# A change to a kernel

A Trainium2 kernel in Tile. Each change is traced through the code before it is run; then its result is given, and at the end why.

## The inputs

From the reference program:

~~~python
D_MODEL = 1024
BATCH = 1
SEQ = 512
DEPTH = 2
D_FF = 2816
GDN_HEADS = 8
GDN_DK = 128
GDN_DV = 128
CONV_K = 4
CHUNK = 64
MLA_HEADS = 8
Q_LORA = 384
KV_LORA = 256
QK_NOPE = 128
QK_ROPE = 64
V_HEAD = 128
ROPE_THETA = 10000.0
Q_BLOCK = 128
EPS = 1e-6
N_MOD = 9
GDN_QK = GDN_HEADS * GDN_DK
GDN_V = GDN_HEADS * GDN_DV
GDN_CONV_C = 2 * GDN_QK + GDN_V
MLA_QK = QK_NOPE + QK_ROPE
IN_SIZES = (GDN_CONV_C, GDN_V, GDN_HEADS, GDN_HEADS, Q_LORA, KV_LORA, QK_ROPE, D_MODEL, D_MODEL)
N_IN = GDN_CONV_C + GDN_V + 2 * GDN_HEADS + Q_LORA + KV_LORA + QK_ROPE + 2 * D_MODEL
kernel_name = 'hybrid_gdn_mla_macaron_adaln'
~~~

The reference program's inputs, by name, type and shape:

~~~text
x: float32 [1, 512, 1024]
c: float32 [1, 1024]
positions: int32 [1, 512]
ada_w: float32 [2, 1024, 9216]
ada_b: float32 [2, 9216]
norm_ffn1: float32 [2, 1024]
ffn1_w1: float32 [2, 1024, 2816]
ffn1_w3: float32 [2, 1024, 2816]
ffn1_w2: float32 [2, 2816, 1024]
norm_mix: float32 [2, 1024]
w_in: float32 [2, 1024, 6864]
gdn_conv: float32 [2, 4, 3072]
gdn_a_log: float32 [2, 8]
gdn_dt_bias: float32 [2, 8]
gdn_out_gain: float32 [2, 128]
mla_q_lat_gain: float32 [2, 384]
mla_kv_lat_gain: float32 [2, 256]
mla_w_q_up: float32 [2, 384, 1536]
mla_w_kv_up: float32 [2, 256, 2048]
mla_q_norm: float32 [2, 192]
mla_k_norm: float32 [2, 192]
w_branch_a: float32 [2, 1024, 1024]
w_branch_b: float32 [2, 1024, 1024]
w_out: float32 [2, 1024, 1024]
norm_ffn2: float32 [2, 1024]
ffn2_w1: float32 [2, 1024, 2816]
ffn2_w3: float32 [2, 1024, 2816]
ffn2_w2: float32 [2, 2816, 1024]
~~~

## The kernel

This version passes the check below. Parts that the changes do not touch are left out, as marked.

~~~python
import math
from contextlib import ExitStack
import concourse.bass as bass
import concourse.tile as tile
from concourse import mybir
from concourse._compat import with_exitstack
F32 = mybir.dt.float32
F32R = mybir.dt.float32r
I32 = mybir.dt.int32
AF = mybir.ActivationFunctionType
ALU = mybir.AluOpType
AX = mybir.AxisListType
P = 128
SEQ = 512
D = 1024
KT = D // P
NT = SEQ // P
DEPTH = 2
DFF = 2816
FT = DFF // P
THIRDS = ((0, 8), (8, 16), (16, 22))
HEADS = 8
NI = HEADS * NT
QL = 3
KL = 2
NOPE = 128
ROPE = 64
QK = NOPE + ROPE
PAIRS = HEADS // 2
EPS = 1e-6
NEG = -1e30
HALVES = ((0, 256), (256, 512))
FULL = ((0, 512),)
FILL_INVERT = (12, 12, 12, 12, 12, 12, 12, 8, 8, 8)
FILL_DELTA = ((0, 2, 2), (2, 2, 2), (2, 2, 2), (2, 2, 2))
FILL_ATTEND = (0, 0, 0, 0, 0, 5, 5, 5)
FILL_ATTEND_LAST = (2,) * 8
NORM_AT = (1, 3)
BEGIN = "kkkwwwwwwkwkkkk"
BEGIN_PE = (1, 2)
WQ, WK, WV, WZ, WLAT, WMISC, WGA, WGB = 0, 8, 16, 24, 32, 37, 38, 46
N_WIN = 54
V_NORM, V_ADAB, V_CONV, V_OG, V_QLG, V_KVG, V_QN, V_KN, V_ALOG, V_DTB, V_QPE, V_KPE = (
    0, 24, 96, 192, 193, 196, 198, 199, 200, 208, 216, 280)
N_VEC = 344
C_ID, C_NEG, C_NEGT, C_INVF = 0, 128, 256, 384
N_CONST = 416
BUFS = {
    "raw": 2, "wlo": 3, "whi": 3, "hhi": 1, "hlo": 1, "A": 2, "O": 8, "M": 1, "L": 5, "c3": 5, "cv": 3, "g": 7,
    "s1": 6, "vec": 2, "mod": 2, "nr": 4, "nv": 4, "sc4": 2, "ssq": 2, "sso": 2, "som": 2, "s2": 2, "mx": 4, "smx": 4,
    "ss": 2, "scl": 2, "rk": 2, "acc": 3, "sm": 2, "sc": 2, "po": 1,
}
ALIGN = {"hhi": 2048, "hlo": 2048, "A": 2048, "kph": 256, "c3": 256, "L": 512, "O": 256, "whi": 256, "wlo": 256}
class Trunk:
    def __init__(self, ctx, tc, aps):
        self.tc = tc
        self.nc = tc.nc
        self.ap = aps
        self.sb = ctx.enter_context(tc.tile_pool(name="sb", bufs=1))
        self.ps = ctx.enter_context(tc.tile_pool(name="ps", bufs=1, space=bass.MemoryType.PSUM))
        self.count = 0
        self.pin = False
        self.units, self.body, self.ahead = [], None, None
        self.queue = []
    def order(self, i):
        return self.tc.keep_in_program_order(i)
    def mm(self, *a, **k):
        i = self.nc.tensor.matmul(*a, **k)
        if self.pin:
            self.tc.keep_in_program_order(i)
    def tr(self, *a, **k):
        i = self.nc.tensor.transpose(*a, **k)
        if self.pin:
            self.tc.keep_in_program_order(i)
    def t(self, tag, shape, dt=F32):
        self.count += 1
        return self.sb.tile(list(shape), dt, tag=tag, name=f"{tag}_{self.count}", bufs=BUFS.get(tag, 1),
                            align_bytes=ALIGN.get(tag))
    def p(self, tag, shape=(P, SEQ)):
        self.count += 1
        return self.ps.tile(list(shape), F32, tag=tag, name=f"{tag}_{self.count}", bufs=BUFS[tag])
    def slab(self, src, n, place=None):
        nc = self.nc
        raw = self.t("raw", [P, 1024])
        hi, lo = place or (self.t("whi", [P, 1024], F32R), self.t("wlo", [P, 1024], F32R))
        nc.sync.dma_start(raw[:, :n], src)
        for a in range(0, n, 512):
            s = slice(a, min(a + 512, n))
            nc.scalar.copy(hi[:, s], raw[:, s])
            nc.vector.tensor_sub(lo[:, s], raw[:, s], hi[:, s].bitcast(F32))
        return hi, lo
    def mm3(self, out, w, x, start, stop):
        nc = self.nc
        self.mm(out, w[0], x[0], start=start, stop=False)
        self.mm(out, w[0], x[1], start=False, stop=False)
        self.mm(out, w[1], x[0], start=False, stop=stop)
    def split(self, hi, lo, src, scale=None):
        nc = self.nc
        if scale is None:
            nc.scalar.copy(hi, src)
            nc.vector.tensor_sub(lo, src, hi.bitcast(F32))
        else:
            nc.scalar.activation(hi, src, AF.Identity, scale=scale)
            nc.vector.scalar_tensor_tensor(lo, src, scale, hi.bitcast(F32), ALU.mult, ALU.subtract)
    def proj(self, out, w, acts, cols=(0, 512), ks=None):
        a, b = cols
        n = len(acts)
        for k in range(n) if ks is None else ks:
            xh, xl = acts[k]
            ws = slice(k * P, (k + 1) * P)
            self.mm3(out[:, a:b], (w[0][:, ws], w[1][:, ws]), (xh[:, a:b], xl[:, a:b]), k == 0, k == n - 1)
    def proj_steps(self, out, w, acts):
        for k in range(len(acts)):
            self.proj(out, w, acts, ks=(k,))
            yield
    def run_unit(self, unit):
        load, body = unit
        for _ in body(load()):
            pass
    def fill(self, n):
        for _ in range(n):
            while True:
                if self.body is None:
                    if not self.units:
                        return
                    load, body = self.units.pop(0)
                    self.body = body(self.ahead or load())
                    self.ahead = self.units[0][0]() if self.units else None
                if next(self.body, 0) != 0:
                    break
                self.body = None
    def fill_all(self):
        while self.units or self.body:
            self.fill(1)
    def hacts(self):
        return [(self.hhi[:, k, :], self.hlo[:, k, :]) for k in range(KT)]
    def setup(self):
        nc = self.nc
        self.one = self.t("ones", [P, 1])
        nc.vector.memset(self.one, 1.0)
        self.ones = self.one[:].to_broadcast([P, P])
        self.x = self.t("M", [P, KT, SEQ])
        self.condb = self.t("L", [P, D])
# ... lines 144 to 146 left out
        nc.sync.dma_start(ct, self.ap["c"])
        nc.sync.dma_start(self.condb, self.ap["crow"].to_broadcast([P, D]))
        self.cond = self.t("cond", [P, KT])
        self.const = self.t("const", [P, N_CONST])
        self.ident = self.const[:, C_ID:C_ID + P]
        self.neg = self.const[:, C_NEG:C_NEG + P]
        self.negt = self.const[:, C_NEGT:C_NEGT + P]
        nc.sync.dma_start(self.ident, self.ap["consts"][:, C_ID:C_ID + P])
        return ct
    def setup_late(self):
        nc = self.nc
        nc.sync.dma_start(self.const[:, P:], self.ap["consts"][:, P:])
        upper = self.t("s1", [P, P])
        nc.sync.dma_start(upper, self.ap["upper"])
        self.upper = self.t("upper", [P, P], F32R)
        nc.vector.tensor_copy(self.upper, upper)
    def rope_tables(self):
        nc = self.nc
        half = ROPE // 2
        n = NT * half
        pi_ = self.t("pos_i", [P, NT], I32)
# ... lines 168 to 195 left out
    def layer_vectors(self, l):
        nc = self.nc
        vec = self.t("vec", [P, N_VEC])
        nc.sync.dma_start(vec, self.ap["vec"][l])
        mod = self.t("mod", [P, 72])
        return vec, mod
    def ada_block(self, l, j, i, mod):
        raw = self.t("L", [P, D])
        self.nc.sync.dma_start(raw, self.ap["ada_w"][l, j, i])
        o = j * KT + i
        self.order(self.nc.vector.scalar_tensor_tensor(raw, raw, 1.0, self.condb, ALU.mult, ALU.mult,
                                                       accum_out=mod[:, o:o + 1]))
    def ada_block_pe(self, i, out):
        raw = self.t("L", [P, KT, P])
        self.nc.sync.dma_start(raw, self.ap["ada_s"][i])
        for k in range(KT):
            self.mm(out, raw[:, k, :], self.cond[:, k:k + 1], start=k == 0, stop=k == KT - 1)
    def ada_chunk(self, l, j, vec, mod):
        def step(i):
            self.ada_block(l, j, i, mod)
            if i == KT - 1:
                o = j * KT
                self.nc.vector.tensor_add(mod[:, o:o + KT], mod[:, o:o + KT], vec[:, V_ADAB + o:V_ADAB + o + KT])
        return [lambda i=i: step(i) for i in range(KT)]
    def tick(self, n=1):
        for _ in range(n):
            if self.queue:
                self.queue.pop(0)()
    def drain(self):
        while self.queue:
            self.queue.pop(0)()
    def set_gain(self, j, vec, mod):
        gain = self.t(f"gain{j}", [P, KT])
        o = (3 * j + 1) * KT
        self.nc.vector.scalar_tensor_tensor(gain, mod[:, o:o + KT], 1.0,
                                            vec[:, V_NORM + j * KT:V_NORM + (j + 1) * KT], ALU.add, ALU.mult)
        return gain
    def set_gate(self, j, mod):
        gate = self.t(f"gate{j}", [P, KT])
        self.nc.vector.tensor_scalar(gate, mod[:, (3 * j + 2) * KT:(3 * j + 3) * KT], 0.5, 0.5, ALU.mult, ALU.add)
        return gate
    def norm_square(self, k, cols):
        nc = self.nc
        a, b = cols
        if k == 0:
            if a == 0:
                self.ss = self.t("g", [P, SEQ])
            nc.scalar.activation(self.ss[:, a:b], self.x[:, k, a:b], AF.Square)
        else:
            sq = self.t("g", [P, SEQ])
            nc.scalar.activation(sq[:, a:b], self.x[:, k, a:b], AF.Square)
            nc.vector.tensor_add(self.ss[:, a:b], self.ss[:, a:b], sq[:, a:b])
    def rsqrt(self, out, a, table=True):
        nc = self.nc
        n = out.shape[-1]
        if table:
            nc.scalar.activation(out, a, AF.Sqrt)
            nc.vector.reciprocal(out, out)
        else:
            nc.vector.tensor_scalar(out.bitcast(I32), a.bitcast(I32), -0.5, float(0x5F3759DF), ALU.mult, ALU.add)
        t = self.t("nr", [P, NI])[:, :n]
        for _ in range(1 if table else 3):
            nc.vector.scalar_tensor_tensor(t, out, -0.5, out, ALU.mult, ALU.mult)
            nc.vector.tensor_mul(t, t, a)
            nc.vector.scalar_tensor_tensor(out, t, 1.5, out, ALU.add, ALU.mult)
    def norm_scale(self, cols):
        nc = self.nc
        a, b = cols
        n = (b - a) // P
        ps = self.p("sm", [P, n, P])
        for i in range(n):
            self.mm(ps[:, i, 0:1], self.ss[:, a + i * P:a + (i + 1) * P], self.one, start=True, stop=True)
        var, rn = self.t("nv", [P, NT])[:, :n], self.t("nv", [P, NT])[:, :n]
        nc.vector.tensor_scalar(var, ps[:, :, 0], 1.0 / D, EPS, ALU.mult, ALU.add)
        self.rsqrt(rn, var, True)
        yield
        rb = self.p("po", [P, n, P])
        for i in range(n):
            self.mm(rb[:, i, :], rn[:, i:i + 1].to_broadcast([P, P]), self.ident, start=True, stop=True)
        yield rb[:].rearrange("p t c -> p (t c)")
    def norm(self, j, gain, mod, cols):
        scale = self.norm_scale(cols)
        for _ in range(2):
            self.pin = cols[0] == 0
            rb = next(scale)
            self.pin = False
            if rb is None:
                yield
        self.norm_apply(j, gain, mod, cols, rb)
    def norm_apply(self, j, gain, mod, cols, rb):
        nc = self.nc
        a, b = cols
        if a == 0:
            self.hhi = self.t("hhi", [P, KT, SEQ], F32R)
            self.hlo = self.t("hlo", [P, KT, SEQ], F32R)
        for k in range(KT):
            h = self.t("g", [P, SEQ])
            sh = mod[:, 3 * j * KT + k:3 * j * KT + k + 1]
            hi, lo = self.hhi[:, k, a:b], self.hlo[:, k, a:b]
            nc.vector.scalar_tensor_tensor(h[:, a:b], self.x[:, k, a:b], gain[:, k:k + 1], rb, ALU.mult, ALU.mult)
            nc.scalar.activation(hi, h[:, a:b], AF.Identity, bias=sh)
            if k % 4 == 1:
                nc.scalar.activation(h[:, a:b], h[:, a:b], AF.Identity, bias=sh)
                nc.gpsimd.tensor_sub(lo, h[:, a:b], hi.bitcast(F32))
            else:
                nc.vector.scalar_tensor_tensor(lo, h[:, a:b], sh, hi.bitcast(F32), ALU.add, ALU.subtract)
    def residual(self, m, ps, gate, cols):
        a, b = cols
        self.nc.vector.scalar_tensor_tensor(self.x[:, m, a:b], ps[:, a:b], gate[:, m:m + 1], self.x[:, m, a:b],
                                            ALU.mult, ALU.add)
    def close(self, get, acts, gate, finish, spare=(), ahead=None):
        late = KT - len(spare)
        for m in range(late):
# ... lines 309 to 311 left out
            self.residual(m, ps, gate, FULL[0])
            if finish is not None:
                finish(m, FULL[0])
            self.tick()
        ws = [get(m, place) for m, place in zip(range(late, KT), spare)]
        if ahead is not None:
            ahead()
        self.tick(len(ws))
        norms = []
        for (a, b), tag in zip(HALVES if ws else (), ("acc", "sc")):
            for m, s in zip(range(late, KT), ws):
# ... lines 323 to 325 left out
                norm = finish(m, (a, b))
                if norms and m - late in NORM_AT:
                    next(norms[0], None)
                if norm is not None:
                    norms.append(norm)
        for norm in norms:
            for _ in norm:
                pass
    def ffn_early(self, l, w):
        return [self.slab(self.ap[f"{w}_{n}"][l, m].rearrange("p k c -> p (k c)"), 1024)
                for n, m in (("w1", 0), ("w3", 0), ("w1", 1))]
    def ffn(self, l, w, gate, finish, early, ahead=None):
# ... lines 338 to 341 left out
        def up_slab(src, m):
            return self.slab(src[l, m].rearrange("p k c -> p (k c)"), 1024)
        def glu(m, ps1, ps3):
# ... lines 345 to 353 left out
            else:
                o = self.t("O", [P, 2, SEQ], F32R)
                hi, lo = o[:, 0, :], o[:, 1, :]
            self.split(hi, lo, s)
            g[m] = (hi, lo)
        def up(m):
            s1 = up_slab(w1, m)
            s3 = up_slab(w3, m)
            ps1, ps3 = self.p("acc"), self.p("sc")
            self.proj(ps1, s1, acts)
            self.proj(ps3, s3, acts)
            glu(m, ps1, ps3)
            if m > 2:
                self.tick(2)
# ... lines 368 to 380 left out
        def first_begun():
            n = len(early) // 2
            s = up_slab(w3, n)
            for m in range(n):
                glu(m, early[2 * m], early[2 * m + 1])
            ps = self.p("sc")
            self.proj(ps, s, acts)
            glu(n, early[2 * n], ps)
            return n + 1
        def down(i):
            k0, k1 = THIRDS[i]
            xs = [g[k] for k in range(k0, k1)]
            get = lambda m, place=None: self.slab(w2[l, m, :, k0:k1, :].rearrange("p k c -> p (k c)"), (k1 - k0) * P,
                                                  place)
            spare = []
            if i == 2:
                for _ in range(2):
                    sp = self.t("A", [P, 4, 1024], F32R)
                    spare += [(sp[:, 0], sp[:, 1]), (sp[:, 2], sp[:, 3])]
            self.close(get, xs, gate, finish if i == 2 else None, spare, ahead if i == 2 else None)
# ... lines 401 to 409 left out
    def conv(self, ps, vec, tile_index, out):
        nc = self.nc
        w = [vec[:, V_CONV + 4 * tile_index + j:V_CONV + 4 * tile_index + j + 1] for j in range(4)]
        acc = self.t("cv", [P, SEQ])
        nc.scalar.activation(acc, ps, AF.Identity, scale=w[3])
        for j in range(3):
            s = 3 - j
            nc.vector.scalar_tensor_tensor(acc[:, s:], ps[:, :SEQ - s], w[j], acc[:, s:], ALU.mult, ALU.add)
        th = self.t("cv", [P, SEQ])
        nc.scalar.activation(th, acc, AF.Tanh, scale=0.5)
        nc.vector.scalar_tensor_tensor(out, th, 1.0, acc, ALU.add, ALU.mult)
    def token_major(self, src):
        ps = self.p("sm", [P, NT, P])
        for c in range(NT):
            self.tr(ps[:, c, :], src[:, c * P:(c + 1) * P], self.ident)
        return ps
    def sum_squares(self, src, out):
        nc = self.nc
        sq = self.t("g", [P, NT, P])
        nc.scalar.activation(sq, src, AF.Square)
        nc.vector.tensor_reduce(out, sq, axis=AX.X, op=ALU.add)
    def win(self, l, m):
        return self.slab(self.ap["w_in"][l, m].rearrange("p k c -> p (k c)"), 1024)
    def gates(self, misc, vec):
# ... lines 434 to 441 left out
        nc.scalar.activation(S3(th), hc(ROPE), AF.Tanh, scale=0.5)
# ... lines 443 to 472 left out
        G = t("G")
# ... lines 474 to 480 left out
    def cum_rows(self, gt, h):
        ps = self.p("sm", [P, NT, P])
        for c in range(NT):
            i = h * NT + c
            for part in ("ghi", "glo"):
                self.mm(ps[:, c, :], gt[part][:, i:i + 1].to_broadcast([P, P]), self.upper,
                                      start=part == "ghi", stop=part == "glo")
        return ps
    def decay(self, gt, h, rows):
        nc = self.nc
        hs = slice(h * NT, (h + 1) * NT)
        e = self.t("g", [P, NT, P])
        nc.vector.tensor_sub(e, rows, gt["G"][:, hs].unsqueeze(2).to_broadcast([P, NT, P]))
        nc.gpsimd.tensor_add(e, e, self.neg.unsqueeze(1).to_broadcast([P, NT, P]))
        nc.scalar.activation(e, e, AF.Exp)
        nc.gpsimd.tensor_mul(e, e, gt["kap"][:, hs].unsqueeze(2).to_broadcast([P, NT, P]))
        return e
# ... lines 498 to 512 left out
    def invert(self, mall, tt):
        nc = self.nc
        B = 32
# ... lines 516 to 540 left out
        QUADS = [(slice(16 * i, 16 * i + 16), 16 * i, slice(a * B, (a + 1) * B), slice((a + 1) * B, (a + 2) * B), i, a)
# ... lines 542 to 563 left out
        for ns, n0, sa, sb_, i, a in reversed(QUADS):
            ps2 = self.p(tags[i], [P, 16, B])
            for n in range(16):
                self.mm(ps2[sa, n, :], pq[sb_, n0 + n, :], yd[sb_, n0 + n, :], start=True, stop=True)
            nc.scalar.activation(tt[sa, ns, sb_], ps2[sa], AF.Copy, scale=-1.0)
        yield
        p2 = [self.t("O", [P, 16, 64]) for _ in range(2)]
        for i in range(2):
            for q in range(2):
                ps = self.p(tags[q], [P, 8, 64])
                for n in range(8):
                    m = 16 * i + 8 * q + n
                    self.mm(ps[64:, n, :], mall[0:64, m, 64:], x64[i][0:64, 8 * q + n, :],
                                     start=True, stop=True)
                nc.vector.tensor_copy(p2[i][64:, 8 * q:8 * q + 8, :], ps[64:])
        yield
        for i in range(2):
            for q in range(2):
                ps2 = self.p(tags[q], [P, 8, 64])
                m0 = 16 * i + 8 * q
                for n in range(8):
                    self.mm(ps2[0:64, n, :], p2[i][64:, 8 * q + n, :], tt[64:, m0 + n, 64:],
                                     start=True, stop=True)
                nc.scalar.activation(tt[0:64, m0:m0 + 8, 64:], ps2[0:64], AF.Copy, scale=-1.0)
    def gdn_units(self, l, h, vec, st):
        nc = self.nc
        acts = self.hacts()
        def qv(i, w):
            if i == 0:
                st["qv"] = self.t("O", [P, 2, SEQ])
            ps = self.p("acc")
            yield from self.proj_steps(ps, w, acts)
            self.conv(ps, vec, (h, 16 + h)[i], st["qv"][:, i, :])
        def z(w):
            ps = self.p("acc")
            yield from self.proj_steps(ps, w, acts)
            zt = self.t("cv", [P, SEQ])
            nc.scalar.activation(zt, ps, AF.Tanh, scale=0.5)
            st["z2"] = self.t("c3", [P, SEQ])
            nc.vector.scalar_tensor_tensor(st["z2"], zt, 1.0, ps, ALU.add, ALU.mult)
        load = lambda m: lambda: self.win(l, m + h)
        return [(load(WQ), lambda w: qv(0, w)), (load(WV), lambda w: qv(1, w)), (load(WZ), z)]
    def gdn_prep(self, l, h, gt, kT, st):
        nc = self.nc
        hs = slice(h * NT, (h + 1) * NT)
        bc = lambda col: col[:, hs].unsqueeze(2).to_broadcast([P, NT, P])
        qT, vT = st["qv"][:, 0, :], st["qv"][:, 1, :]
        e = self.t("g", [P, NT, P])
        nc.sync.dma_start(e, self.ap["spill_e"][l, h])
        kv = self.t("L", [P, 2, NT, P])
        kd, vn = kv[:, 0], kv[:, 1]
        yield
        nc.vector.tensor_mul(vn, self.token_major(vT), bc(gt["nh"]))
        nc.vector.tensor_mul(kd, self.token_major(kT), bc(gt["kd"]))
        yield
        kq = self.p("sm", [P, NT, P])
        for c in range(NT):
            cs = slice(c * P, (c + 1) * P)
            self.mm(kq[:, c, :], kT[:, cs], qT[:, cs], start=True, stop=True)
        nc.vector.tensor_mul(e, kq, e)
        st["ssq"] = self.t("ssq", [P, NT])
        self.sum_squares(self.token_major(qT), st["ssq"])
        st.update(qT=qT, e=e, kd=kd, vn=vn, osb=self.t("g", [P, NT, P]), state=None)
    def gdn_chunk(self, h, c, gt, kT, tt, st):
        nc = self.nc
        i = h * NT + c
        cs = slice(c * P, (c + 1) * P)
        state = st["state"]
        if c:
            ks = self.p("sc", [P, P])
            self.mm(ks, kT[:, cs], state, start=True, stop=True)
            r = self.t("s1", [P, P])
            nc.vector.scalar_tensor_tensor(r, ks, gt["eG"][:, i:i + 1], st["vn"][:, c, :], ALU.mult, ALU.subtract)
            yield
        else:
            yield
            r = st["vn"][:, 0, :]
        vp = self.p("sc", [P, P])
        self.mm(vp, tt[:, i, :], r, start=True, stop=True)
        v = self.t("s1", [P, P])
        nc.vector.tensor_scalar(v, vp, -1.0 if c else 1.0, None, ALU.mult)
        yield
        if c < NT - 1:
            sp = self.p("sc", [P, P])
            self.mm(sp, st["kd"][:, c, :], v, start=True, stop=True)
            new = self.t("s1", [P, P])
            if c:
# ... lines 651 to 656 left out
        if c:
            self.mm(op[:, 0, :], st["qT"][:, cs], state, start=True, stop=True)
        self.mm(op[:, 1, :], st["e"][:, c, :], v, start=True, stop=True)
        if c:
            nc.scalar.activation(o, op[:, 0, :], AF.Copy, scale=gt["eG"][:, i:i + 1])
            nc.vector.tensor_add(o, o, op[:, 1, :])
        else:
            nc.scalar.copy(o, op[:, 1, :])
        if c == 0:
            st["sso"] = self.t("sso", [P, NT])
        nc.scalar.activation(op[:, 0, :], o, AF.Square, accum_out=st["sso"][:, c:c + 1])
        yield
    def gdn_tail(self, st):
        nc = self.nc
# ... lines 671 to 673 left out
        nc.vector.scalar_tensor_tensor(a, a, 1.0 / P, ssq, ALU.mult, ALU.add)
        self.rsqrt(m[:], a[:])
        nc.vector.tensor_mul(osb, osb, m[:].unsqueeze(2).to_broadcast([P, NT, P]))
        yield
        ot = self.p("po")
        for c in range(NT):
            self.tr(ot[:, c * P:(c + 1) * P], osb[:, c, :], self.ident)
        nc.vector.scalar_tensor_tensor(z2, ot, self.ogh, z2, ALU.mult, ALU.mult)
        o = self.t("O", [P, 2, SEQ], F32R)
        self.split(o[:, 0, :], o[:, 1, :], z2)
        st["o"] = (o[:, 0, :], o[:, 1, :])
    def latent_units(self, l, vec, ms, out):
        nc = self.nc
        acts = self.hacts()
        keep = {}
        def unit(i, w):
            ps = self.p("acc")
            yield from self.proj_steps(ps, w, acts)
            s2 = self.t("cv", [P, SEQ])
            nc.scalar.activation(s2, ps, AF.Square)
            if i in (0, QL):
                keep["sq"] = s2
            else:
                nc.vector.tensor_add(keep["sq"], keep["sq"], s2)
            la = self.t("L", [P, 2, SEQ], F32R)
            gcol = V_QLG + i
            self.split(la[:, 0, :], la[:, 1, :], ps, vec[:, gcol:gcol + 1])
            out.append((la[:, 0, :], la[:, 1, :]))
            if i in (QL - 1, QL + KL - 1):
                s = self.p("sm", [P, NT, P])
                for c in range(NT):
                    self.mm(s[:, c, :], keep["sq"][:, c * P:(c + 1) * P], self.ones, start=True, stop=True)
                which = 0 if i < QL else 1
                n = (QL, KL)[which] * P
                nc.vector.tensor_scalar(ms[:, which, :], s[:, :, 0], 1.0 / n, EPS, ALU.mult, ALU.add)
        return [(lambda i=i: self.win(l, WLAT + i), lambda w, i=i: unit(i, w)) for i in range(QL + KL)]
    def rope(self, out, x, a, b, heads):
        nc = self.nc
        half = ROPE // 2
        ab = lambda t, lo, n: t[:, lo:lo + n].unsqueeze(1).to_broadcast([P, heads, n])
        sw, xa = self.t("s1", [P, heads, ROPE]), self.t("s1", [P, heads, ROPE])
        nc.gpsimd.tensor_mul(xa, x, ab(a, 0, ROPE))
        nc.gpsimd.tensor_mul(sw[:, :, 0:half], x[:, :, half:ROPE], ab(b, 0, half))
        nc.gpsimd.tensor_mul(sw[:, :, half:ROPE], x[:, :, 0:half], ab(b, half, half))
        for i in range(2):
            nc.gpsimd.tensor_add(out[:, :, i], xa, sw)
    def rope_gains(self, vec, col, tag):
        nc = self.nc
        half = ROPE // 2
        ab = self.t(tag, [P, 2, NT, ROPE])
        a, b = ab[:, 0], ab[:, 1]
        g1 = vec[:, col:col + half].unsqueeze(1).to_broadcast([P, NT, half])
        g2 = vec[:, col + half:col + ROPE].unsqueeze(1).to_broadcast([P, NT, half])
        nc.gpsimd.tensor_mul(a[:, :, 0:half], self.cos, g1)
        nc.gpsimd.tensor_mul(a[:, :, half:], self.cos, g2)
        nc.gpsimd.tensor_mul(b[:, :, 0:half], self.sin, g2)
        nc.gpsimd.tensor_scalar(b[:, :, 0:half], b[:, :, 0:half], -1.0, None, ALU.mult)
        nc.gpsimd.tensor_mul(b[:, :, half:], self.sin, g1)
        return a, b
    def mla_keys_pe(self, misc, vec):
        nc = self.nc
        ka, kb = self.rope_gains(vec, V_KPE, "g")
        kr = self.t("kr", [P, NT, ROPE])
        sspe = self.t("sspe", [P, NT])
        sq = self.t("g", [P, NT, ROPE])
        nc.scalar.activation(sq, misc[:, :, 0:ROPE], AF.Square)
        nc.vector.tensor_reduce(sspe, sq, axis=AX.X, op=ALU.add)
        half = ROPE // 2
        sw = self.t("g", [P, NT, ROPE])
        nc.gpsimd.tensor_mul(kr, misc[:, :, 0:ROPE], ka)
        nc.gpsimd.tensor_mul(sw[:, :, 0:half], misc[:, :, half:ROPE], kb[:, :, 0:half])
        nc.gpsimd.tensor_mul(sw[:, :, half:], misc[:, :, 0:half], kb[:, :, half:])
        nc.gpsimd.tensor_add(kr, kr, sw)
        return kr, sspe
    def mla_make(self, l, pr, lat, mla, st):
        nc = self.nc
        ql, kl = lat[:QL], lat[QL:]
        A = self.t("A", [P, KT, SEQ])
        two = lambda tag: (lambda t: [t[:, i] for i in range(2)])(self.t(tag, [P, 2, SEQ], F32R))
        one = lambda: [self.t("c3", [P, SEQ], F32R)[:] for _ in range(2)]
        qp, kph, kpl = (two("O"), two("O"), two("O")) if pr % 2 else (one(), two("kph"), one())
        V = A[:, 4:6, :].rearrange("p a b -> p (a b)").rearrange("p (t c) -> p t c", t=NT)
        kraw = A[:, 6:8, :].rearrange("p a b -> p (a b)").rearrange("p (t h d) -> p t h d", t=NT, h=2)
        wq_ap, wkv_ap = self.ap["w_q_up"], self.ap["w_kv_up"]
        wqs = [self.slab(wq_ap[l, pr, :, 0:2, :].rearrange("p k c -> p (k c)"), 4 * QK),
               self.slab(wq_ap[l, pr, :, 2:3, :].rearrange("p k c -> p (k c)"), 2 * QK)]
        wkv = self.slab(wkv_ap[l, pr].rearrange("p k c -> p (k c)"), 1024)
        ss = self.t("ss", [P, 2, NT, 2])
        def query_tail(t, qtm, qr):
            ts_ = slice(t * P, (t + 1) * P)
            tp = self.p("sm", [P, 4, P])
            for i in range(2):
                self.tr(tp[:, i, :], qtm[:, i, 0:NOPE], self.ident)
            for i in range(2):
                self.tr(tp[:, 2 + i, :], qr[:, i].rearrange("p a d -> p (a d)"), self.ident)
            nc.scalar.activation(A[:, 0:2, ts_], tp[:, 0:2, :], AF.Identity, scale=mla["gqk"])
            for i in range(2):
                nc.scalar.copy(qp[i][:, ts_], tp[:, 2 + i, :])
                nc.vector.tensor_sub(qp[i][ROPE:, ts_], tp[ROPE:, 2 + i, :], qp[i][ROPE:, ts_].bitcast(F32))
        tail = None
        for t in range(NT):
            ts_ = slice(t * P, (t + 1) * P)
            ps = self.p("acc", [P, 2, QK])
            p2 = ps[:].rearrange("p h d -> p (h d)")
            for k in range(QL):
                whi, wlo = wqs[k // 2]
                cs = slice((k % 2) * 2 * QK, (k % 2 + 1) * 2 * QK)
                self.mm3(p2, (ql[k][0][:, ts_], ql[k][1][:, ts_]), (whi[:, cs], wlo[:, cs]), k == 0, k == QL - 1)
            qtm = self.t("cv", [P, 2, QK])
            nc.scalar.copy(qtm, ps)
            nc.scalar.activation(ps, ps, AF.Square)
            nc.vector.tensor_reduce(ss[:, 0, t, :], ps, axis=AX.X, op=ALU.add)
            qr = self.t("s2", [P, 2, 2, ROPE])
            self.rope(qr, qtm[:, :, NOPE:QK], mla["qa"][:, t, :], mla["qb"][:, t, :], 2)
            if tail is not None:
                query_tail(*tail)
            tail = (t, qtm, qr)
            pk = self.p("acc")
            for k in range(KL):
                cs = slice(k * 512, (k + 1) * 512)
                self.mm3(pk, (kl[k][0][:, ts_], kl[k][1][:, ts_]), (wkv[0][:, cs], wkv[1][:, cs]), k == 0, k == KL - 1)
            kn = pk[:, 0:256].rearrange("p (h d) -> p h d", h=2)
            nc.vector.tensor_scalar(V[:, t, :], pk[:, 256:512], mla["rkv"][:, t:t + 1], None, ALU.mult)
            nc.scalar.copy(kraw[:, t], kn)
            nc.scalar.activation(kn, kn, AF.Square)
            nc.vector.tensor_reduce(ss[:, 1, t, :], kn, axis=AX.X, op=ALU.add)
            yield
        query_tail(*tail)
        b2 = lambda col: col.unsqueeze(2).to_broadcast([P, NT, 2])
        nc.vector.tensor_scalar(ss[:, 0], ss[:, 0], 1.0 / QK, None, ALU.mult)
        nc.vector.tensor_add(ss[:, 0], ss[:, 0], b2(mla["qms"][:]))
        nc.vector.tensor_mul(ss[:, 1], ss[:, 1], b2(mla["rkv2"][:]))
        nc.vector.tensor_add(ss[:, 1], ss[:, 1], b2(mla["kpe"][:]))
        scl = self.t("scl", [P, 2, NT, 2])
        self.rsqrt(scl[:].rearrange("p a t h -> p (a t h)"), ss[:].rearrange("p a t h -> p (a t h)"))
        nc.vector.tensor_scalar(scl[:, 0], scl[:, 0], QK ** -0.5, None, ALU.mult)
        rk = self.t("rk", [P, NT, 2])
        nc.vector.tensor_mul(rk, scl[:, 1], b2(mla["rkv"][:]))
        for t in range(NT):
            ts_ = slice(t * P, (t + 1) * P)
            kr = kraw[:, t]
            nc.vector.tensor_mul(kr, kr, rk[:, t, :].unsqueeze(2).to_broadcast([P, 2, P]))
            kp = self.t("s2", [P, 2, 2, ROPE])
            for i in range(2):
                nc.vector.tensor_scalar(kp[:, i], mla["kr"][:, t, :].unsqueeze(1).to_broadcast([P, 2, ROPE]),
                                        scl[:, 1, t, i:i + 1], None, ALU.mult)
            tp = self.p("sm", [P, 4, P])
            for i in range(2):
                self.tr(tp[:, i, :], kr[:, i, :], self.ident)
            for i in range(2):
                self.tr(tp[:, 2 + i, :], kp[:, i].rearrange("p a d -> p (a d)"), self.ident)
            nc.vector.tensor_copy(A[:, 2:4, ts_], tp[:, 0:2, :])
            for i in range(2):
                self.split(kph[i][:, ts_], kpl[i][:, ts_], tp[:, 2 + i, :])
        st.update(A=A, V=V, scl=scl, qp=qp, kph=kph, kpl=kpl)
    def attend(self, st, hh, i, out_tag, outs):
        nc = self.nc
        A, V, scl = st["A"], st["V"], st["scl"]
        n = (i + 1) * P
        qs = slice(i * P, n)
        ps = self.p("sc")
        self.mm(ps[:, :n], A[:, hh, qs], A[:, 2 + hh, :n], start=True, stop=False)
        self.mm(ps[:, :n], st["qp"][hh][:, qs], st["kph"][hh][:, :n], start=False, stop=False)
        self.mm(ps[:, :n], st["qp"][hh][:, qs], st["kpl"][hh][:, :n], start=False, stop=True)
        nc.vector.tensor_add(ps[:, qs], ps[:, qs], self.negt)
        mx = self.t("mx", [P, 1])
        nc.vector.tensor_reduce(mx, ps[:, :n], axis=AX.X, op=ALU.max)
        sc = scl[:, 0, i, hh:hh + 1]
        nc.vector.tensor_scalar(mx, mx, sc, -1.0, ALU.mult, ALU.mult)
        pr = self.t("g", [P, SEQ])
        sm = self.t("smx", [P, 1])
        nc.scalar.activation(pr[:, :n], ps[:, :n], AF.Exp, bias=mx, scale=sc, accum_out=sm)
        nc.vector.reciprocal(sm, sm)
        nc.vector.tensor_scalar(pr[:, :n], pr[:, :n], sm, None, ALU.mult)
        yield
        pt = self.p("sm")
        for k in range(i + 1):
            ks = slice(k * P, (k + 1) * P)
            self.tr(pt[:, ks], pr[:, ks], self.ident)
        pT = self.t("g", [P, SEQ])
        nc.scalar.copy(pT[:, :n], pt[:, :n])
        yield
        if i == 0:
            st["po"] = self.p("po")
        po = st["po"]
        for k in range(i + 1):
            self.mm(po[:, qs], V[:, k, hh * P:(hh + 1) * P], pT[:, k * P:(k + 1) * P],
                             start=k == 0, stop=k == i)
        if i == NT - 1:
            o = self.t(out_tag, [P, 2, SEQ], F32R)
            self.split(o[:, 0, :], o[:, 1, :], po)
            outs.append((o[:, 0, :], o[:, 1, :]))
    def mix_early(self, l):
        return [self.win(l, WMISC), self.win(l, WK), self.win(l, WK + 1)]
    def mix(self, l, vec, gate, finish, ws, ahead):
# ... lines 869 to 880 left out
        mT = self.t("cv", [P, SEQ])
        nc.scalar.copy(mT, pp[0])
        misc = self.t("g", [P, NT, ROPE + 2 * HEADS])
        nc.vector.tensor_copy(misc, self.token_major(mT)[:, :, 0:ROPE + 2 * HEADS])
        gt = self.gates(misc, vec)
        for n in ("ssk", "kap", "kd", "nh"):
# ... lines 887 to 897 left out
        hu = [self.gdn_units(l, h, vec, heads[h]) for h in range(HEADS)]
        ms = self.t("ms", [P, 2, NT])
        lat = []
        lat_units = self.latent_units(l, vec, ms, lat)
        units = [lat_units[0], lat_units[1], hu[0][2], hu[1][2], hu[0][0], hu[0][1], hu[1][0], hu[1][1], lat_units[2],
                 hu[2][2], hu[2][0], hu[2][1]]
        for h in (HEADS - 2, HEADS - 1):
            self.run_unit(units.pop(0))
            self.key_system(l, gt, h, kT[h], mall)
        kr, sspe = self.mla_keys_pe(misc, vec)
        nc.vector.tensor_mul(gt["kd"], gt["kap"], gt["dl"])
        nh = gt["nh"]
        nc.vector.tensor_scalar(nh, gt["ssk"], 0.25, EPS, ALU.mult, ALU.add)
        rs = self.t("s1", [P, NI])
        self.rsqrt(rs[:], nh[:])
        nc.vector.tensor_mul(nh, nh, rs)
        self.ogh = self.t("ogh", [P, 1])
        nc.vector.tensor_scalar(self.ogh, vec[:, V_OG:V_OG + 1], 0.5, None, ALU.mult)
        tt = self.t("A", [P, NI, P])
        self.units = units + [u for h in range(3, HEADS) for u in hu[h]]
        for i, _ in enumerate(self.invert(mall, tt)):
            self.fill(FILL_INVERT[i])
        t1 = []
        def ga_unit(m, w):
            if m == 0:
                t1.append(self.t("M", [P, KT, SEQ]))
            ps = self.p("acc")
            yield from self.proj_steps(ps, w, acts)
            nc.scalar.activation(t1[0][:, m, :], ps, AF.Tanh, scale=0.5)
        gas = [(lambda m=m: self.win(l, WGA + m), lambda w, m=m: ga_unit(m, w)) for m in range(KT)]
        self.units += gas + lat_units[3:]
        for _ in self.gdn_prep(l, 0, gt, kT[0], heads[0]):
            pass
        tail = iter(())
        for h in range(HEADS):
            prep = self.gdn_prep(l, h + 1, gt, kT[h + 1], heads[h + 1]) if h + 1 < HEADS else iter(())
            for c in range(NT):
                for i, _ in enumerate(self.gdn_chunk(h, c, gt, kT[h], tt, heads[h])):
                    if c == 1 and i == 2:
                        next(tail, None)
                    if c > 0 and i == 0:
                        next(prep, None)
                    self.fill(FILL_DELTA[c][i])
            tail = self.gdn_tail(heads[h])
            next(tail)
        self.fill(2)
        next(tail, None)
        self.fill_all()
        ga = [st["o"] for st in heads]
        qa, qb = self.rope_gains(vec, V_QPE, "c3")
        rkv, rkv2, kpe, qms, gqk = (self.t(n, [P, w]) for n, w in
                                    (("rkv", NT), ("rkv2", NT), ("kpe", NT), ("qms", NT), ("gqk", 1)))
        self.rsqrt(rkv[:], ms[:, 1, :])
        nc.vector.tensor_mul(rkv2, rkv, rkv)
        nc.vector.tensor_scalar(rkv2, rkv2, 1.0 / QK, None, ALU.mult)
        nc.vector.tensor_scalar(kpe, sspe, 1.0 / QK, EPS, ALU.mult, ALU.add)
        nc.vector.tensor_scalar(qms, ms[:, 0, :], EPS, None, ALU.mult)
        nc.vector.tensor_mul(gqk, vec[:, V_QN:V_QN + 1], vec[:, V_KN:V_KN + 1])
        mla = dict(rkv=rkv, rkv2=rkv2, kpe=kpe, qms=qms, gqk=gqk, kr=kr, qa=qa, qb=qb)
        def a_unit(m, w):
            ps = self.p("acc")
            yield from self.proj_steps(ps, w, ga)
            nc.vector.scalar_tensor_tensor(t1[0][:, m, :], t1[0][:, m, :], 1.0, ps, ALU.add, ALU.mult)
        later = [(lambda m=m: self.slab(self.ap["w_branch_a"][l, m].rearrange("p k c -> p (k c)"), 1024),
                  lambda w, m=m: a_unit(m, w)) for m in range(KT)]
        def gb_unit(m, w):
            ps = self.p("acc")
            yield from self.proj_steps(ps, w, acts)
            gate_b = self.t("g", [P, SEQ])
            nc.scalar.activation(gate_b, ps, AF.Tanh, scale=0.5)
            nc.scalar.dma_start(self.ap["spill_b"][l, m], gate_b)
        gbs = [(lambda m=m: self.win(l, WGB + m), lambda w, m=m: gb_unit(m, w)) for m in range(KT)]
        pairs = [{} for _ in range(PAIRS)]
        ob = []
        for _ in self.mla_make(l, 0, lat, mla, pairs[0]):
            pass
        for u in later:
            self.run_unit(u)
        wait = []
        for pr in range(PAIRS):
            last = pr + 1 == PAIRS
            make = iter(()) if last else self.mla_make(l, pr + 1, lat, mla, pairs[pr + 1])
            for step in range(2 * NT):
                cur = self.attend(pairs[pr], step // NT, step % NT, "O" if pr < 2 else "L", ob)
                next(cur)
                wait.append(cur)
                if step < 5:
                    next(make, None)
                elif step == 5 and not last:
                    self.units += gbs[2 * pr:2 * pr + 2]
                if last and step == 0:
                    self.units += gbs[6:]
                if len(wait) > 1:
                    next(wait[-2])
                if len(wait) > 2:
                    self.fill((FILL_ATTEND_LAST if last else FILL_ATTEND)[step])
                    next(wait.pop(0), None)
            if not last:
                self.fill_all()
        next(wait[-1])
        self.fill_all()
        for cur in wait:
            next(cur, None)
        yh = self.t("A", [P, KT, SEQ], F32R)
        yl = self.t("A", [P, KT, SEQ], F32R)
        for m in range(KT):
            w = self.slab(self.ap["w_branch_b"][l, m].rearrange("p k c -> p (k c)"), 1024)
            gate_b = self.t("c3", [P, SEQ])
            nc.sync.dma_start(gate_b, self.ap["spill_b"][l, m])
            ps = self.p("acc")
            self.proj(ps, w, ob)
            y = self.t("g", [P, SEQ])
            nc.vector.scalar_tensor_tensor(y, gate_b, 1.0, ps, ALU.add, ALU.mult)
            nc.gpsimd.tensor_add(y, y, t1[0][:, m, :])
            self.split(yh[:, m, :], yl[:, m, :], y)
        ys = [(yh[:, k, :], yl[:, k, :]) for k in range(KT)]
        self.x = self.t("M", [P, KT, SEQ])
# ... lines 1015 to 1019 left out
    def begin(self, ct, vec, mod):
        nc, ordered = self.nc, self.order
        w1, w3 = self.ap["ffn1_w1"], self.ap["ffn1_w3"]
        self.pin = True
        ss = self.t("g", [P, SEQ])
        for k in range(KT):
            sq = self.t("g", [P, SEQ]) if k else ss
            ordered(nc.scalar.activation(sq, self.x[:, k, :], AF.Square))
            if k:
                ordered(nc.vector.tensor_add(ss, ss, sq))
        ps = self.p("sm", [P, NT, P])
        for i in range(NT):
            self.mm(ps[:, i, 0:1], ss[:, i * P:(i + 1) * P], self.one, start=True, stop=True)
        ordered(nc.scalar.activation(self.cond, ct, AF.Silu))
        ordered(nc.scalar.activation(self.condb, self.condb, AF.Silu))
        nc.scalar.dma_start(self.ap["spill_c"], self.condb)
        var, rn, t = (self.t(n, [P, NT]) for n in ("nv", "nv", "nr"))
        ordered(nc.vector.tensor_scalar(var, ps[:, :, 0], 1.0 / D, EPS, ALU.mult, ALU.add))
        ordered(nc.scalar.activation(rn, var, AF.Sqrt))
        ordered(nc.vector.reciprocal(rn, rn))
        ordered(nc.vector.scalar_tensor_tensor(t, rn, -0.5, rn, ALU.mult, ALU.mult))
        ordered(nc.vector.tensor_mul(t, t, var))
        ordered(nc.vector.scalar_tensor_tensor(rn, t, 1.5, rn, ALU.add, ALU.mult))
        rp = self.p("po", [P, NT, P])
        for i in range(NT):
            self.mm(rp[:, i, :], rn[:, i:i + 1].to_broadcast([P, P]), self.ident, start=True, stop=True)
        rb = self.t("c3", [P, SEQ])
        ordered(nc.scalar.copy(rb, rp[:].rearrange("p t c -> p (t c)")))
        shp = self.p("po", [P, KT])
        self.hhi = self.t("hhi", [P, KT, SEQ], F32R)
# ... lines 1050 to 1059 left out
        def low():
            if late:
                k, h, sh = late.pop()
                ordered(nc.vector.scalar_tensor_tensor(acts[k][1], h, sh, acts[k][0].bitcast(F32), ALU.add,
                                                       ALU.subtract))
                ks.append(k)
                for s, p in zip(slabs, prods):
                    self.proj(p, s, acts, ks=(k,))
        k = 0
        for what in BEGIN:
            if what == "w":
# ... lines 1071 to 1075 left out
                for a in (0, 512):
                    s = slice(a, a + 512)
                    ordered(nc.scalar.copy(hi[:, s], raw[:, s]))
                    ordered(nc.vector.tensor_sub(lo[:, s], raw[:, s], hi[:, s].bitcast(F32)))
                slabs.append((hi, lo))
# ... lines 1081 to 1099 left out
        low()
        self.pin = False
        return prods
    def run(self, out):
# ... lines 1104 to 1108 left out
        nxt = {}
        def then(make, *a):
            def ahead():
                nxt["w"] = make(*a)
            return ahead
        for l in range(DEPTH):
            state = {}
            def done(j, v, md):
                def finish(m, cols):
                    self.norm_square(m, cols)
                    if m < KT - 1:
                        return None
                    if cols[0] == 0:
                        state[j] = self.set_gain(j, v, md)
                    return self.norm(j, state[j], md, cols)
                return finish
# ... lines 1125 to 1143 left out
                def emit(m, cols):
                    a, b = cols
                    nc.sync.dma_start(out[:, m, a:b], self.x[:, m, a:b])
                self.ffn(l, "ffn2", _Lazy(lambda: self.set_gate(2, mod)), emit, nxt["w"])
class _Lazy:
    def __init__(self, make):
        self.make = make
        self.tile = None
    def __getitem__(self, key):
        if self.tile is None:
            self.tile = self.make()
        return self.tile[key]
@with_exitstack
def trunk_kernel(ctx: ExitStack, tc: tile.TileContext, aps: dict, out: bass.AP):
    Trunk(ctx, tc, aps).run(out)
def layout(inp):
    import numpy as np
    f = {k: np.asarray(v) for k, v in inp.items()}
    L = DEPTH
    A = np.ascontiguousarray
    f32 = np.float32
    def mtiles(w):
        K, M = w.shape[1:]
        return A(w.reshape(L, K // P, P, M // P, P).transpose(0, 3, 2, 1, 4))
    def cols(v):
        return v.reshape(L, -1, P).transpose(0, 2, 1)
    def rows(v):
        return np.broadcast_to(v[:, None, :], (L, P, v.shape[1]))
# ... lines 1172 to 1207 left out
def kernel(**inputs):
# ... lines 1209 to 1212 left out
    for name, a in layout(inputs).items():
        arrays[f"in_{name}"] = a
        aps[name] = nc.dram_tensor(f"in_{name}", a.shape, mybir.dt.from_np(a.dtype), kind="ExternalInput").ap()
    aps["spill_e"] = nc.dram_tensor("spill_e", (DEPTH, HEADS, P, NT, P), F32, kind="Internal").ap()
    aps["spill_b"] = nc.dram_tensor("spill_b", (DEPTH, KT, P, SEQ), F32, kind="Internal").ap()
    aps["spill_c"] = nc.dram_tensor("spill_c", (P, D), F32, kind="Internal").ap()
    aps["spill"] = nc.dram_tensor("spill", (P, KT, SEQ), F32, kind="Internal").ap()
    out = nc.dram_tensor("out_xT", (P, KT, SEQ), F32, kind="ExternalOutput").ap()
# ... lines 1221 to 1226 left out
~~~

## The check

Each version is built for the chip and then run in the instruction-level simulator with its race detector on. The run must end, and the outputs must be finite and agree with the reference within bounds. A version can fail by a data race, a semaphore race, a deadlock, NaN or inf, wrong values, a read of memory that it has not written, or a refusal by the build. The simulator fills memory that was never written with NaN and refuses most reads of bytes that still belong to an earlier tile. Tile gives a tile its slot at its first write; tiles of one tag take their slots in the order in which the code first writes them, while other ready work may be reordered; a deadlock over slots is found when the kernel is built. The race detector takes semaphore waits and drains, with what follows from them, as order. Queue order serves between TensorE's matmuls and transposes, except in the row-tile case below; on another engine it does not order a compute instruction's write after an earlier compute instruction's read, whatever the distance. It also counts as data races, when nothing orders them, two engines on one PSUM bank and 32-partition quadrant, reads included; two matmuls from different row tiles of one tiling mode into one bank and quadrant; and two Pool instructions in which different Q7 cores both read or both write the same 16 partitions, the cores being counted from each operand's start partition. A wait on an engine's compute instruction covers its earlier compute instructions. Most reads of SBUF or PSUM bytes last written under another tensor's name are refused, padding included.

## Change 1, to the kernel above

~~~diff
--- before.py
+++ after.py
@@ -31,10 +31,12 @@
 NEG = -1e30
 HALVES = ((0, 256), (256, 512))
 FULL = ((0, 512),)
+SIDES = ((slice(0, ROPE), slice(ROPE, P)), (slice(ROPE, P), slice(0, ROPE)))
 FILL_INVERT = (12, 12, 12, 12, 12, 12, 12, 8, 8, 8)
 FILL_DELTA = ((0, 2, 2), (2, 2, 2), (2, 2, 2), (2, 2, 2))
-FILL_ATTEND = (0, 0, 0, 0, 0, 5, 5, 5)
+FILL_ATTEND = (0, 0, 0, 0, 4, 4, 4, 4)
 FILL_ATTEND_LAST = (2,) * 8
+FILL_MAKE = (4, 8, 8, 12, 16, 16)
 NORM_AT = (1, 3)
 BEGIN = "kkkwwwwwwkwkkkk"
 BEGIN_PE = (1, 2)
@@ -267,7 +269,7 @@
             self.mm(ps[:, i, 0:1], self.ss[:, a + i * P:a + (i + 1) * P], self.one, start=True, stop=True)
         var, rn = self.t("nv", [P, NT])[:, :n], self.t("nv", [P, NT])[:, :n]
         nc.vector.tensor_scalar(var, ps[:, :, 0], 1.0 / D, EPS, ALU.mult, ALU.add)
-        self.rsqrt(rn, var, True)
+        self.rsqrt(rn, var, False)
         yield
         rb = self.p("po", [P, n, P])
         for i in range(n):
@@ -715,8 +717,7 @@
         nc.gpsimd.tensor_mul(xa, x, ab(a, 0, ROPE))
         nc.gpsimd.tensor_mul(sw[:, :, 0:half], x[:, :, half:ROPE], ab(b, 0, half))
         nc.gpsimd.tensor_mul(sw[:, :, half:ROPE], x[:, :, 0:half], ab(b, half, half))
-        for i in range(2):
-            nc.gpsimd.tensor_add(out[:, :, i], xa, sw)
+        nc.gpsimd.tensor_add(out, xa, sw)
     def rope_gains(self, vec, col, tag):
         nc = self.nc
         half = ROPE // 2
@@ -764,12 +765,11 @@
             tp = self.p("sm", [P, 4, P])
             for i in range(2):
                 self.tr(tp[:, i, :], qtm[:, i, 0:NOPE], self.ident)
-            for i in range(2):
-                self.tr(tp[:, 2 + i, :], qr[:, i].rearrange("p a d -> p (a d)"), self.ident)
+            self.tr(tp[:, 2, :], qr[:].rearrange("p a d -> p (a d)"), self.ident)
             nc.scalar.activation(A[:, 0:2, ts_], tp[:, 0:2, :], AF.Identity, scale=mla["gqk"])
-            for i in range(2):
-                nc.scalar.copy(qp[i][:, ts_], tp[:, 2 + i, :])
-                nc.vector.tensor_sub(qp[i][ROPE:, ts_], tp[ROPE:, 2 + i, :], qp[i][ROPE:, ts_].bitcast(F32))
+            for i, (own, other) in enumerate(SIDES):
+                nc.scalar.copy(qp[i][own, ts_], tp[own, 2, :])
+                nc.vector.tensor_sub(qp[i][other, ts_], tp[own, 2, :], qp[i][own, ts_].bitcast(F32))
         tail = None
         for t in range(NT):
             ts_ = slice(t * P, (t + 1) * P)
@@ -783,7 +783,7 @@
             nc.scalar.copy(qtm, ps)
             nc.scalar.activation(ps, ps, AF.Square)
             nc.vector.tensor_reduce(ss[:, 0, t, :], ps, axis=AX.X, op=ALU.add)
-            qr = self.t("s2", [P, 2, 2, ROPE])
+            qr = self.t("s2", [P, 2, ROPE])
             self.rope(qr, qtm[:, :, NOPE:QK], mla["qa"][:, t, :], mla["qb"][:, t, :], 2)
             if tail is not None:
                 query_tail(*tail)
@@ -805,26 +805,30 @@
         nc.vector.tensor_mul(ss[:, 1], ss[:, 1], b2(mla["rkv2"][:]))
         nc.vector.tensor_add(ss[:, 1], ss[:, 1], b2(mla["kpe"][:]))
         scl = self.t("scl", [P, 2, NT, 2])
-        self.rsqrt(scl[:].rearrange("p a t h -> p (a t h)"), ss[:].rearrange("p a t h -> p (a t h)"))
+        self.rsqrt(scl[:].rearrange("p a t h -> p (a t h)"), ss[:].rearrange("p a t h -> p (a t h)"), False)
         nc.vector.tensor_scalar(scl[:, 0], scl[:, 0], QK ** -0.5, None, ALU.mult)
         rk = self.t("rk", [P, NT, 2])
         nc.vector.tensor_mul(rk, scl[:, 1], b2(mla["rkv"][:]))
+        yield
         for t in range(NT):
             ts_ = slice(t * P, (t + 1) * P)
             kr = kraw[:, t]
             nc.vector.tensor_mul(kr, kr, rk[:, t, :].unsqueeze(2).to_broadcast([P, 2, P]))
-            kp = self.t("s2", [P, 2, 2, ROPE])
+            kp = self.t("s2", [P, 2, ROPE])
             for i in range(2):
-                nc.vector.tensor_scalar(kp[:, i], mla["kr"][:, t, :].unsqueeze(1).to_broadcast([P, 2, ROPE]),
-                                        scl[:, 1, t, i:i + 1], None, ALU.mult)
+                nc.vector.tensor_scalar(kp[:, i], mla["kr"][:, t, :], scl[:, 1, t, i:i + 1], None, ALU.mult)
             tp = self.p("sm", [P, 4, P])
             for i in range(2):
                 self.tr(tp[:, i, :], kr[:, i, :], self.ident)
-            for i in range(2):
-                self.tr(tp[:, 2 + i, :], kp[:, i].rearrange("p a d -> p (a d)"), self.ident)
+            self.tr(tp[:, 2, :], kp[:].rearrange("p a d -> p (a d)"), self.ident)
             nc.vector.tensor_copy(A[:, 2:4, ts_], tp[:, 0:2, :])
-            for i in range(2):
-                self.split(kph[i][:, ts_], kpl[i][:, ts_], tp[:, 2 + i, :])
+            for i, (own, _) in enumerate(SIDES):
+                self.split(kph[i][own, ts_], kpl[i][own, ts_], tp[own, 2, :])
+            if t == 1:
+                yield
+        for i, (own, other) in enumerate(SIDES):
+            nc.scalar.copy(kph[i][other], kph[i][own].bitcast(F32))
+            nc.vector.tensor_copy(kpl[i][other], kpl[i][own].bitcast(F32))
         st.update(A=A, V=V, scl=scl, qp=qp, kph=kph, kpl=kpl)
     def attend(self, st, hh, i, out_tag, outs):
         nc = self.nc
@@ -947,7 +951,7 @@
         qa, qb = self.rope_gains(vec, V_QPE, "c3")
         rkv, rkv2, kpe, qms, gqk = (self.t(n, [P, w]) for n, w in
                                     (("rkv", NT), ("rkv2", NT), ("kpe", NT), ("qms", NT), ("gqk", 1)))
-        self.rsqrt(rkv[:], ms[:, 1, :])
+        self.rsqrt(rkv[:], ms[:, 1, :], False)
         nc.vector.tensor_mul(rkv2, rkv, rkv)
         nc.vector.tensor_scalar(rkv2, rkv2, 1.0 / QK, None, ALU.mult)
         nc.vector.tensor_scalar(kpe, sspe, 1.0 / QK, EPS, ALU.mult, ALU.add)
@@ -969,10 +973,10 @@
         gbs = [(lambda m=m: self.win(l, WGB + m), lambda w, m=m: gb_unit(m, w)) for m in range(KT)]
         pairs = [{} for _ in range(PAIRS)]
         ob = []
-        for _ in self.mla_make(l, 0, lat, mla, pairs[0]):
-            pass
-        for u in later:
-            self.run_unit(u)
+        self.units += later
+        for i, _ in enumerate(self.mla_make(l, 0, lat, mla, pairs[0])):
+            self.fill(FILL_MAKE[i])
+        self.fill_all()
         wait = []
         for pr in range(PAIRS):
             last = pr + 1 == PAIRS
@@ -981,9 +985,8 @@
                 cur = self.attend(pairs[pr], step // NT, step % NT, "O" if pr < 2 else "L", ob)
                 next(cur)
                 wait.append(cur)
-                if step < 5:
-                    next(make, None)
-                elif step == 5 and not last:
+                next(make, None)
+                if step == 4 and not last:
                     self.units += gbs[2 * pr:2 * pr + 2]
                 if last and step == 0:
                     self.units += gbs[6:]
~~~

### Trace

1. Hunks in order.
- Constants: `SIDES` (partitions 0:64 and 64:128, own/other), new `FILL_ATTEND`, new `FILL_MAKE` of six entries.
- `norm_scale`: `rsqrt` without the table; tags `nv`, `nr`.
- `rope`: one `tensor_add` into `out`.
- `query_tail`: one transpose into `tp[:, 2, :]` (`sm`), `qp` written by halves.
- `qr` becomes `[P, 2, 64]` (`s2`).
- Key tail: table-free `rsqrt`, two new yields, `kp` shrunk, `kph`/`kpl` split by halves and copied across.
- `rkv`: table-free `rsqrt`.
- Pair 0 of `mla_make` interleaved with `later` (`whi`, `wlo`, `acc`).
- Attend loop: `make` advanced on every step, `gbs` queued at step 4.

2. Table-free `rsqrt`. The first line reads `a.bitcast(I32)`, computes `-0.5 * bits + 0x5F3759DF` in fp32 and writes int32. Rounding near 1.6e9 is 128 bit units, about 1.5e-5 relative, small beside the seed's 3.4 % error. Each Newton trip gives about 1.5e²: 1.8e-3, 5e-6, then fp32 rounding. Every input carries `EPS` and is positive. The widths are 2, 4 and 16, inside `nr`'s 32 columns, and all operands are SBUF tiles on VectorE. No printed call took this branch before, so the builder's acceptance of int32 operands with float immediates is untested; the arithmetic holds.

3. Query halves. `qr` viewed as `[P, 128]` transposes so that head 0 sits on partitions 0:64 and head 1 on 64:128. For i = 0, `qp[0][0:64]` gets hi and `qp[0][64:128]` gets lo; i = 1 is mirrored. All 128 partitions are written for each `ts_`. `tensor_sub` has one PSUM input and one SBUF input, both starting on `own`, so it is not a pair of SBUF inputs in different quadrants. The output starts 64 partitions away from the inputs; whether that is legal for 64 channels, the Trainium skill does not say. `tp` is one bank and one tile, read by two engines, which Tile serialises per bank.

4. Key halves. `split` writes `own` for t = 0..3, then the copies fill `other` over all 512 columns. `kph` and `kpl` hold the same values on both halves, so the contraction gives (hi + lo)·kh and (hi + lo)·kl whichever half holds hi. `st.update` follows the copies.

5. Yield count. `mla_make` yields four times in the t loop, once after `rk`, once at t == 1: six, matching `FILL_MAKE`. In the attend loop, steps 0..5 take the six yields, step 6 runs to `st.update`, and step 7 finds it exhausted. The next pair's state is therefore set before its first `attend`. `FILL_MAKE` sums to 64 = 8 units × 8 steps; `fill_all` finishes the last body.

6. Slab slots for pair 0: can the interleave fit in `"whi": 3, "wlo": 3`? The earlier `fill_all` leaves `body` and `ahead` empty, and older slabs have only earlier readers. The first `next` on `mla_make` writes three slabs: `wqs[0]`, `wqs[1]`, `wkv`. These take all three `whi` slots. Each is read on every trip t = 0..3: `wqs[k // 2]` by the `ps` matmuls and `wkv` by the `pk` matmuls. None is released before the t = 3 matmuls run. After the t = 0 yield, `fill(4)` pops `later[0]`, calls `load()` (fourth `whi` tile), and calls `self.units[0][0]()` for `ahead` (fifth). The fourth tile's first write, `nc.scalar.copy(hi[:, s], raw[:, s])`, needs a slot, so it waits for t = 3. That alone is no cycle, since other ready work may be reordered.

7. Do the t = 3 matmuls depend on the blocked slab? The `acc` tag has 3 slots and its tiles are first written in code order:
- t = 0: `ps`, `pk`
- `fill(4)`: `a_unit(0)` takes `self.p("acc")`, first written by `proj_steps(ps, w, ga)` with k = 0, which reads the fourth slab
- t = 1: `ps`, `pk`, then `fill(8)` opens `a_unit(1)`'s tile
- t = 2 and t = 3: `ps`, `pk`

The `ps` of t = 1 follows `a_unit(0)`'s tile in tag `acc`, so its first write cannot come before that tile's first matmul. That matmul needs the fourth `whi` tile. The fourth tile needs `wqs[0]`, `wqs[1]` or `wkv` released. Each release needs matmuls of t = 1, 2 and 3, whose `acc` tiles come after `a_unit(0)`'s. The cycle is closed: `a_unit(0)` matmul → `whi` slot → t = 1..3 matmuls → `acc` order → `a_unit(0)` matmul. The fourth `wlo` tile needs the same slabs released. No `place` is passed to these slabs, and `BUFS` is unchanged. In the passing code `run_unit(u)` began only after `mla_make` had ended, so all readers of the three slabs came earlier in `acc` order.

8. Attend loop, slabs. The t loop ends at step 3, and `gbs` are queued at step 4, where `fill(4)` loads two slabs. All readers of the three `mla_make` slabs are earlier in both tags, so these loads get their slots. Two units give 16 steps and the fills give 4 × 4 = 16.

9. Attend loop, other tags. `s2` has 2 slots: `query_tail` of `qr(3)` runs at step 4 and `kp(0)` is first written at step 5, with every `qr` reader earlier in the code. `sm` has 2 slots: each `tp` and `pt` is written and read within one stretch between yields. `kph` (one slot) and `kpl` are now first written at step 5 instead of step 4. Even pairs are made while an odd pair, which uses `O`, attends; the previous even pair's scores are finished. For `O` with 8 slots while pair 1 is made: `ga` is released by `later`, leaving `qp`, `kph`, `kpl` and two outputs. These places add no fault.

10. `c3` with 5 slots in pair 0: the rope gains take one, `qp` two and `kpl` two, as before the change; `a_unit` takes none. `A` is untouched by `later`. Tiles only shrink, so no space sum is needed. The bodies left out (`invert`, `close`, `run` and others) do not decide anything here.

11. Weighing. The slot cycle of steps 6 and 7 follows from printed lines and holds on every schedule. It arises in layer 0 at the first `fill(FILL_MAKE[0])`, and a deadlock over slots is found at build time, before any simulation. A refusal of the int32 `tensor_scalar` or of the partition-shifted writes is only possible; the int32 line is traced earlier, but no stated rule forbids either. The forecast is a deadlock between `whi`/`wlo` slots and `acc` order.

Verdict before the run: it deadlocks (chance of passing: 6 in 100).

### Result

The version deadlocked.

~~~text
DeadlockException: Deadlock detected!
Tile gqk_3235_18696 (needed by I-18712, InstTensorTensor from kernel.py::959) is waiting for a slot of tag 'gqk' of pool 'sb' (bufs=1); all of that tag's slots are held by gqk_1144_6482.
Tile M_1692_9153 (needed by I-9154, InstDMACopy from kernel.py::1019) is waiting for a slot of tag 'M' of pool 'sb' (bufs=1); all of that tag's slots are held by M_964_5722.
Tile whi_1169_6561 (needed by I-6564, InstTensorCopy from kernel.py::91) is waiting for a slot of tag 'whi' of pool 'sb' (bufs=3); all of that tag's slots are held by whi_1153_6506, whi_1156_6514, whi_1159_6520.
Tile raw_1182_6643 (needed by I-6646, InstDMACopy from kernel.py::88) is waiting for a slot of tag 'raw' of pool 'sb' (bufs=2); all of that tag's slots are held by raw_1168_6560, raw_1171_6568.
If the tiles on a line above must be live at the same time, raise bufs= for their tag or give some of them another tag.
  line 1224, in kernel: with tile.TileContext(nc) as tc:
~~~

## Trying a fix

Steps 6 and 7 found it: `whi_1169_6561`, `later[0]`'s slab, waits on pair 0's `whi_1153_6506`, `whi_1156_6514` and `whi_1159_6520`. The `raw`, `M` and `gqk` lines follow. Pair 0 can hold fewer `whi`/`wlo` slots; an `A` slot is idle there.

~~~diff
--- before.py
+++ after.py
@@ -757,6 +757,10 @@
         kraw = A[:, 6:8, :].rearrange("p a b -> p (a b)").rearrange("p (t h d) -> p t h d", t=NT, h=2)
         wq_ap, wkv_ap = self.ap["w_q_up"], self.ap["w_kv_up"]
-        wqs = [self.slab(wq_ap[l, pr, :, 0:2, :].rearrange("p k c -> p (k c)"), 4 * QK),
-               self.slab(wq_ap[l, pr, :, 2:3, :].rearrange("p k c -> p (k c)"), 2 * QK)]
+        spare = (None, None)
+        if pr == 0:
+            sp = self.t("A", [P, 4, 1024], F32R)
+            spare = ((sp[:, 0], sp[:, 1]), (sp[:, 2], sp[:, 3]))
+        wqs = [self.slab(wq_ap[l, pr, :, 0:2, :].rearrange("p k c -> p (k c)"), 4 * QK, spare[0]),
+               self.slab(wq_ap[l, pr, :, 2:3, :].rearrange("p k c -> p (k c)"), 2 * QK, spare[1])]
         wkv = self.slab(wkv_ap[l, pr].rearrange("p k c -> p (k c)"), 1024)
         ss = self.t("ss", [P, 2, NT, 2])
~~~

Only `wkv` then stays in `whi`/`wlo`, leaving two slots for the current `later` slab and the one ahead; older readers precede each load. `sp` has the size of an `A` tile and adds no space. With pair 0's own `A` it fills both slots, and it is released before pair 1's `A` is written. Left-out `A` users and the untested table-free `rsqrt` and half-partition writes remain as risks. Chance of passing: 83 in 100.

The patched version passed the check.

The run confirms that with `wqs[0]` and `wqs[1]` in `sp` the build finds no deadlock, and the check passes; the patched version was not run on a chip. The patch cures the fault for the check and keeps `FILL_MAKE` and the interleave. It gives up the spare `A` slot during pair 0: `sp` now precedes pair 0's `A` in that tag. The other pairs load no filler slab before trip 3, so they need no such place.

## Why change 1 failed

The rule that decides the case is stated with the check: a tile gets its slot at its first write, and tiles of one tag are first written in code order. Other ready work may be reordered, but not across that order within `acc`. The message does not name `acc`; that edge follows from the printed lines.

In the earlier kernel `run_unit(u)` began only after `mla_make` ended, so every reader of the three slabs came before the first load of `later`.

On a chip. The build stops while the instructions are being ordered, so no program exists and nothing reaches a chip.

The trace in hindsight. Steps 6 and 7 decided it and hold. The message confirms the wait for a slab slot and its holders; the `acc` edge is not printed in it. The trace named no second fault. Its two open doubts, the int32 `tensor_scalar` in `rsqrt` (step 2) and the writes shifted by 64 partitions (step 3), stand unchanged in the patched version, so the build and the simulator accept them; their behaviour on a chip was not tried.

To carry over. When filler units are moved between the yields of a generator, count the tiles that the generator keeps live across those yields against `bufs` of every tag the filler allocates from. If such a tag has too few free slots for the filler and both sides also share another tag, such as `acc`, check that the first fill comes after the last reader of a held tile, raise `bufs` where space allows, or keep some held tiles in another tag with a free slot.
